# A change to a kernel

A Trainium2 kernel in Tile. Each change is traced through the code before it is run; then its result is given, and at the end why.

## The inputs

From the reference program:

~~~python
D_MODEL = 1024
BATCH = 1
SEQ = 1024
DEPTH = 2
DEC_BATCH = 8
DEC_SEQ = 8
PAST_LEN = 8192
PAGE_SIZE = 128
N_MIXERS = 2
N_A = (DEPTH + 1) // 2
N_B = DEPTH // 2
CONV_A = 3
CONV_B = 31
D_FF = ((8 * D_MODEL // 3 + 255) // 256) * 256
PLE_DIM = 256
RMS_EPS = 1e-6
LN_EPS = 1e-5
kernel_name = "hybrid_shortconv_conformer_decoder_step"
_first_inputs = setup_inputs
_narrow_inputs = setup_inputs
_drawn_inputs = setup_inputs
def setup_inputs(seed: int = 0) -> dict:
    key = jax.random.key(seed)
    ks = iter(jax.random.split(key, 40))
    f32 = jnp.float32
    D = D_MODEL
    def nrm(shape, scale):
        return jax.random.normal(next(ks), shape, f32) * scale
    def gain(shape):
        return 1.0 + nrm(shape, 0.01)
    return {
        "x_prompt": nrm((BATCH, SEQ, D), 1.0),
        "x_sample": nrm((DEC_BATCH, DEC_SEQ, D), 1.0),
        "p_prompt": nrm((DEPTH, BATCH, SEQ, PLE_DIM), 1.0),
        "p_sample": nrm((DEPTH, DEC_BATCH, DEC_SEQ, PLE_DIM), 1.0),
        "state_conv_a": nrm((N_A, DEC_BATCH, CONV_A - 1, D), 1.0),
        "state_conv_b": nrm((N_B, DEC_BATCH, CONV_B - 1, D), 0.5),
        "g_mix": gain((DEPTH, D)),
        "g_ffn": gain((DEPTH, D)),
        "g_ple": gain((DEPTH, D)),
        "g_final": gain((D,)),
        "a_w_in": nrm((N_A, D, 3 * D), D ** -0.5),
        "a_conv": nrm((N_A, CONV_A, D), CONV_A ** -0.5),
        "a_w_out": nrm((N_A, D, D), D ** -0.5),
        "b_w_pw1": nrm((N_B, D, 2 * D), D ** -0.5),
        "b_b_pw1": nrm((N_B, 2 * D), 0.01),
        "b_conv": nrm((N_B, CONV_B, D), CONV_B ** -0.5),
        "b_b_conv": nrm((N_B, D), 0.01),
        "b_ln_g": gain((N_B, D)),
        "b_ln_b": nrm((N_B, D), 0.01),
        "b_w_pw2": nrm((N_B, D, D), D ** -0.5),
        "b_b_pw2": nrm((N_B, D), 0.01),
        "ffn_w_gu": nrm((DEPTH, D, 2 * D_FF), D ** -0.5),
        "ffn_w_down": nrm((DEPTH, D_FF, D), D_FF ** -0.5),
        "ple_w_gate": nrm((DEPTH, D, D), D ** -0.5),
        "ple_w_proj": nrm((DEPTH, PLE_DIM, D), PLE_DIM ** -0.5),
    }
def setup_inputs(seed=0):
    import zlib
    import numpy as np
    out = dict(_first_inputs(seed))
    spreads = {}
    factors = {}
    for name, (base, spread) in spreads.items():
        noise = np.random.default_rng([zlib.crc32(name.encode()), seed]).standard_normal(out[name].shape)
        drawn = base * np.exp(spread * noise) if base else spread * noise
        out[name] = __import__('jax').numpy.asarray(drawn.astype(out[name].dtype))
    for name, factor in factors.items():
        out[name] = (out[name] * factor).astype(out[name].dtype)
    return out
def setup_inputs(seed=0):
    out = dict(_narrow_inputs(seed))
    wider = {'g_mix': 3.67,
     'g_ffn': 8.83,
     'g_ple': 12.0,
     'g_final': 6.4,
     'b_b_pw1': 5.84,
     'b_b_conv': 8.81,
     'b_ln_g': 12.0,
     'b_ln_b': 12.0,
     'b_b_pw2': 11.21}
    for name, times in wider.items():
        mean = out[name].mean()
        out[name] = (mean + times * (out[name] - mean)).astype(out[name].dtype)
    return out
def setup_inputs(seed=0):
    import zlib
    import numpy as np
    out = dict(_drawn_inputs(seed))
    spreads = {}
    factors = {'g_ple': 2.738}
    for name, (base, spread) in spreads.items():
        noise = np.random.default_rng([zlib.crc32(name.encode()), seed]).standard_normal(out[name].shape)
        drawn = base * np.exp(spread * noise) if base else spread * noise
        out[name] = __import__('jax').numpy.asarray(drawn.astype(out[name].dtype))
    for name, factor in factors.items():
        out[name] = (out[name] * factor).astype(out[name].dtype)
    return out
~~~

## The kernel

This version passes the check below. Parts that the changes do not touch are left out, as marked.

~~~python
from collections import deque
from contextlib import ExitStack
import math
import numpy as np
import concourse.bacc as bacc
import concourse.bass as bass
import concourse.tile as tile
from concourse import mybir
from concourse._compat import with_exitstack
from concourse.bass_utils import run_bass_kernel_spmd
F32 = mybir.dt.float32
F32R = mybir.dt.float32r
# ... lines 13 to 15 left out
P = 128
D = 1024
KD = D // P
DFF = 2816
KF = DFF // P
PLE = 256
KP = PLE // P
SEQ = 1024
NS = 8
LS = 8
T = SEQ + NS * LS
CA = 3
CB = 31
HALF = 512
TB = T - HALF
RMS_EPS = 1e-6
LN_EPS = 1e-5
POOL_TAPS = 7
HALF_TILE = 8.0
_V = {}
_nv = 0
for _name, _n in (
    ("g_mix", 2 * KD), ("g_ffn", 2 * KD), ("g_ple", 2 * KD), ("g_final", KD),
    ("a_conv", CA * KD), ("b_b_pw1", 2 * KD), ("b_conv", CB * KD), ("b_b_conv", KD),
    ("b_ln_g", KD), ("b_ln_b", KD), ("b_b_pw2", KD),
):
    _V[_name] = _nv
    _nv += _n
NV = _nv
LA = CA - 1
LB = CB - 1
UA0_COLS = LA + SEQ + NS * (LA + LS)
SMP_A = LA + SEQ
UA_COLS = LB + HALF
UB_COLS = LB + HALF + NS * (LB + LS)
SMP_B = LB + HALF
# ... lines 52 to 58 stand in the diff
WH = KH * P
N_MIX = 4 * KD
N_UNITS_0 = N_MIX + 3 * KF
N_PLE = KD + KP
N_PW1 = 2 * KD
N_UNITS_1 = KD + 3 * KF + KD
N_UNITS = N_UNITS_0 + N_PLE + N_PW1 + KP + N_UNITS_1
class Group:
    def __init__(self, off, n, chunks, base, width):
        self.off, self.n, self.chunks, self.base, self.width = off, n, chunks, base, width
GJ = Group(0, T, [(0, 288), (288, 512), (800, 288)], 224, 1536)
GA = Group(0, HALF, [(0, HALF)], 0, 512)
GB = Group(HALF, TB, [(0, TB // 2), (TB // 2, TB // 2)], HALF - TB // 2, 1024)
GS = Group(0, T, [(0, TH // 2), (TH // 2, TH // 2)], HALF - TH // 2, 1024)
GB1 = Group(HALF, 320, [(0, 320)], 0, 512)
GB2 = Group(HALF + 320, TB - 320, [(0, TB - 320)], 0, 512)
def hidden_order(split):
    starts = np.cumsum([0] + split).tolist()
    ops = [("up", i) for i in range(split[0])]
    for b, n in enumerate(split):
        nxt = range(starts[b + 1], starts[b + 2]) if b + 1 < len(split) else range(0)
        if len(nxt):
            ops.append(("up", nxt[0]))
        ops.append(("down", b, starts[b], n))
        ops += [("up", i) for i in nxt[1:]]
# ... lines 84 to 91 left out
class Paced:
    def __init__(self, engine, fixed, column):
        self.engine, self.fixed, self.column, self.at = engine, fixed, column, 0.0
    def __getattr__(self, name):
        f = getattr(self.engine, name)
        def call(out, *args, **kw):
            if name != "dma_start":
                self.at += self.fixed + self.column * math.prod(out.shape[1:])
            return f(out, *args, **kw)
        return call
    def wait(self, other):
        self.at = max(self.at, other.at)
# ... lines 104 to 108 left out
        self.gpsimd = Paced(nc.gpsimd, 0.05, 0.0022)
        self.sync = nc.sync
class Net:
    RAW, RING = 2, 3
    FIRST = slice(0, 2 * P), slice(2 * P, KD * P)
    def __init__(self, ctx, tc, xT, wall, pT, sa, sb, vecs, yT, sa_p, sa_s, sb_p, sb_s):
        self.ctx, self.tc, self.nc = ctx, tc, Engines(tc.nc)
        self.xT, self.wall, self.pT, self.sa, self.sb, self.vecs = xT, wall, pT, sa, sb, vecs
        self.yT, self.sa_p, self.sa_s, self.sb_p, self.sb_s = yT, sa_p, sa_s, sb_p, sb_s
        first = list(range(N_UNITS_0))
        middle = list(range(N_UNITS_0, N_UNITS_0 + N_PLE + N_PW1))
        proj = list(range(middle[-1] + 1, N_UNITS - N_UNITS_1))
        rest = list(range(N_UNITS - N_UNITS_1, N_UNITS))
        pw1 = middle[-N_PW1:]
        self.order = first + middle + middle[:-N_PW1] + proj[:1] + pw1 + proj[1:] + 2 * rest + rest[-KD:]
        self.raw, self.hi, self.lo = {}, {}, {}
        self.n_raw = self.n_prep = self.blk = 0
# ... lines 126 to 132 stand in the diff
        self.bg = deque()
        self.spare = []
        self.slots = deque(["w"] * self.RING)
        self.shift_late = True
        self.sums_split = True
        self.lanes = [deque(), deque()]
        self.lane_cost = [0.0, HALF_TILE]
        self.pe_later = []
    def wtile(self, name, slot, dtype=F32):
        return self.pw.tile([P, KD * P], dtype, name=name, tag=f"w{slot}", bufs=1)
    def wpair(self):
        i = self.RAW + self.n_conv % self.RING
        self.n_conv += 1
        return self.wtile("whi", i, F32R), self.wtile("wlo", i + self.RING, F32R)
    def fetch_to(self, n):
        while self.n_raw < min(n, self.limit):
            i = self.n_raw % (self.RAW + len(self.spare))
            if i < self.RAW:
                t = self.wtile("wraw", i)
            else:
                t = self.ppl.tile([P, 2, TB], F32, name="wraw2", tag=self.spare[i - self.RAW])
                t = t.rearrange("p a b -> p (a b)")[:, :KD * P]
            self.nc.sync.dma_start(t, self.wall[self.order[self.n_raw]])
            self.raw[self.n_raw] = t
            self.n_raw += 1
    def fetch_first(self, piece):
        for u in range(2):
# ... lines 160 to 162 left out
            self.nc.sync.dma_start(self.raw[u][:, c], self.wall[self.order[u]][:, c])
        self.n_raw = 2
    def prep_first(self, piece):
        nc = self.nc
        for u in range(2):
            if piece == 0:
                self.hi[u], self.lo[u] = self.wpair()
            c = self.FIRST[piece]
            nc.scalar.activation(self.hi[u][:, c], self.raw[u][:, c], AF.Copy)
            (nc.gpsimd if piece else nc.vector).tensor_tensor(
                self.lo[u][:, c], self.raw[u][:, c], self.hi[u][:, c].bitcast(F32), ALU.subtract)
        self.n_prep = 2
    def prep_to(self, n):
        nc = self.nc
        while self.n_prep < min(n, self.limit):
            u = self.n_prep
            self.fetch_to(u + 1)
            raw = self.raw.pop(u)
            kind = self.slots[0]
            self.slots.rotate(-1)
            if kind == "w":
                hi, lo = self.wpair()
            else:
                hi, lo = (
                    self.pX.tile([P, 2, TB], F32R, name=n, tag="C")
                    .rearrange("p a b -> p (a b)")[:, :KD * P] for n in ("whi2", "wlo2"))
            nc.scalar.wait(nc.tensor)
            nc.scalar.activation(hi, raw, AF.Copy)
            if self.order[u] in self.staged:
                nc.sync.dma_start(lo.bitcast(F32), self.staged[self.order[u]])
            else:
                nc.gpsimd.wait(nc.scalar)
                nc.gpsimd.tensor_tensor(lo, raw, hi.bitcast(F32), ALU.subtract)
            self.hi[u], self.lo[u] = hi, lo
            self.n_prep += 1
            self.fetch_to(u + 1 + self.RAW + len(self.spare))
            self.hi.pop(u - len(self.slots), None)
            self.lo.pop(u - len(self.slots), None)
    def stage(self, flush=False):
        nc = self.nc
        if self.stage_slots is None or not flush and nc.tensor.at < self.stage_at:
            return
        self.stage_at = max(self.stage_at + self.STAGE_EVERY, nc.tensor.at - self.STAGE_EVERY / 2)
# ... lines 206 to 208 left out
        if done is not None:
            (u, i), lo = done
            if u not in self.staged:
                self.staged[u] = self.pd.tile([P, KD * P], F32, name=f"dlo{u}")
            nc.scalar.dma_start(self.staged[u][:, i * WH:(i + 1) * WH], lo)
        fetch = self.to_stage and not self.stage_ends
        if self.stage_raw and (len(self.stage_raw) == len(raws) - 2 or not fetch):
            u, raw = self.stage_raw.popleft()
# ... lines 217 to 222 left out
        if fetch:
            u, i = self.to_stage.popleft()
# ... lines 225 to 227 left out
            self.stage_raw.append(((u, i), raw))
    def stage_with(self, his=None, raws=None):
# ... lines 230 to 232 left out
        self.stage_slots, self.stage_at = his and (deque(his), deque(raws)), self.nc.tensor.at
        self.stage_ends = False
    def stage_tiles(self, pool, a, b):
        return [lambda name, dtype, i=i: pool.tile([P, WH], dtype, name=name, tag=f"s{i}", bufs=1) for i in range(a, b)]
    ORDER = "A11", "S2", "S3", "S1", "S4", "A12", "A22"
    ORDER_0 = "A11", "A12", "S2", "S3", "S1", "S4", "A22"
    def pair_fetch(self, i):
        raw = [self.wtile("wraw", k) for k in range(2)]
        self.pairs[i] = {
            n: t[:, c * WH:(c + 1) * WH] for t, n, c in zip(
                (raw[0], raw[0], raw[1], raw[1]), ("A11", "A12", "A21", "A22"), (0, 1, 0, 1))}
        for k, t in enumerate(raw):
            self.nc.sync.dma_start(t, self.wall[N_MIX + 2 * i + k])
    def pair_sums(self, i):
        nc = self.nc
        p = self.pairs[i]
        s = self.pws.tile([P, 4, WH], F32, name="ws", tag="s", bufs=1)
        for k in range(4):
            p[f"S{k + 1}"] = s[:, k]
        for d, a, b, op in ("S1", "A21", "A22", ALU.add), ("S2", "S1", "A11", ALU.subtract), (
                "S4", "A12", "S2", ALU.subtract), ("S3", "A11", "A21", ALU.subtract):
            nc.vector.tensor_tensor(p[d], p[a], p[b], op)
    def pair_cell(self, i, name):
        nc = self.nc
        pool, tag = self.ring[0]
        self.ring.rotate(-1)
        w = pool.tile([P, 2, WH], F32R, name="w7", tag=tag, bufs=1)
        src = self.pairs[i][name]
        nc.scalar.activation(w[:, 0], src, AF.Copy)
        (nc.gpsimd if name[0] == "A" else nc.vector).tensor_tensor(
            w[:, 1], src, w[:, 0].bitcast(F32), ALU.subtract)
        self.cell[i, name] = w
    def product(self, ps, w, xs, ks=range(KD // 2)):
        for k in ks:
            x = xs[k]
            for i, (h, part) in enumerate(((0, 0), (0, 1), (1, 0))):
# ... lines 269 to 274 left out
    def block(self, g, ps, blk, x, first, last):
        u, s = divmod(blk, KD)
        whi = self.hi[u][:, s * P:(s + 1) * P]
        wlo = self.lo[u][:, s * P:(s + 1) * P]
        for i, (w, part) in enumerate(((whi, 0), (whi, 1), (wlo, 0))):
# ... lines 280 to 286 left out
        return self.pps.tile([P, max(g.width, self.PSW)], F32, name="ps", tag="ps")
    def item(self, g, rhs, mid=()):
        ps = self.psum(g)
        for k, x in enumerate(rhs):
            self.prep_to(self.blk // KD + len(self.slots))
            self.block(g, ps, self.blk, x, k == 0, k == len(rhs) - 1)
            self.blk += 1
            self.stage()
            for at, f in mid:
                if at == k:
# ... lines 297 to 299 left out
    def pair(self, g, rhs):
        ps = [self.psum(g) for _ in range(2)]
        self.prep_to(self.blk // KD + len(self.slots))
        for k, x in enumerate(rhs):
            for i in range(2):
                self.block(g, ps[i], self.blk + i * len(rhs) + k, x, k == 0, k == len(rhs) - 1)
        self.blk += 2 * len(rhs)
# ... lines 307 to 313 left out
    def next_bg(self):
        if self.bg:
            return self.bg.popleft()
        live = [i for i in range(2) if self.lanes[i]]
# ... lines 318 to 324 left out
        step = self.lanes[i].popleft()
        self.lane_cost[i] += step[0]
        return step
    def after(self, ahead=None):
        self.later()
        nc = self.nc
        while ahead is not None and max(
                nc.vector.at - ahead, nc.gpsimd.at - ahead - self.POOL_AHEAD) < nc.tensor.at:
# ... lines 333 to 336 left out
    def drain(self):
        while True:
# ... lines 339 to 341 left out
            elif self.pe_later:
# ... lines 343 to 356 left out
    def tmp(self, g, name="t"):
        return self.pt.tile([P, self.TW], F32, name=name, tag="t")[:, :g.n]
    def hs(self, g, j):
        return self.h[j][:, g.off:g.off + g.n]
    def norm_split(self, g, j, gain, by_pool=False):
# ... lines 362 to 365 left out
        if by_pool:
            t = self.tmp(g, "hg")
# ... lines 368 to 373 left out
    def norm_stat(self, g, j, eng=None, sq=None):
        nc = self.nc
        eng = eng or nc.gpsimd
        acc = self.sqacc[:, g.off:g.off + g.n]
        if j == 0:
            nc.scalar.activation(acc, self.hs(g, j), AF.Square)
        else:
            sq = self.tmp(g, "sq") if sq is None else sq
            nc.scalar.activation(sq, self.hs(g, j), AF.Square)
            eng.tensor_tensor(acc, acc, sq, ALU.add)
    def halves(self, g, src):
        if not self.sums_split:
            return [src]
        hi, lo = (
            self.pt.tile([P, self.TW], F32R, name=n, tag="t")[:, :g.n] for n in ("sh", "sl"))
        self.nc.scalar.activation(hi, src, AF.Copy)
        self.nc.vector.tensor_tensor(lo, src, hi.bitcast(F32), ALU.subtract)
        return hi, lo
    def ones_mm(self, ps, parts, c):
        for i, x in enumerate(parts):
            w = self.ones if len(parts) == 1 else self.ones_r
            self.nc.tensor.matmul(ps, w, x[:, c], start=(i == 0), stop=(i == len(parts) - 1))
    def rsqrt(self, v, out, g):
        nc = self.nc
        e = self.tmp(g, "nt")
# ... lines 399 to 401 left out
        nc.vector.scalar_tensor_tensor(out, e, 1.5, out, ALU.add, ALU.mult)
    def sum_p(self, g, parts, use):
        for i, (c, n) in enumerate(g.chunks):
            if not self.PSW:
                ps = self.pps.tile([P, 512], F32, name="st", tag=f"m{i % 2}", bufs=1)[:, :n]
            else:
                ps = self.pps.tile([P, self.PSW], F32, name="ps", tag="ps")[:, :n]
            self.ones_mm(ps, parts, slice(c, c + n))
            use(ps, slice(c, c + n))
    def rms(self, g, begin, end):
        nc = self.nc
        def one():
            self.parts = self.halves(g, self.sqacc[:, g.off:g.off + g.n])
        def two():
            v = self.sqacc if g is GJ else self.tmp(g, "nv")
            self.sum_p(g, self.parts, lambda ps, c: nc.vector.tensor_scalar(
                v[:, c], ps, 1.0 / D, RMS_EPS, ALU.mult, ALU.add))
# ... lines 419 to 422 left out
    def add_h(self, g, j, ps, bias=None):
        h = self.hs(g, j)
        if bias is None:
            self.nc.vector.tensor_tensor(h, ps, h, ALU.add)
        else:
            self.nc.vector.scalar_tensor_tensor(h, ps, bias, h, ALU.add, ALU.add)
    def mixer_a(self, y):
        nc = self.nc
        g = GJ
        r = self.rg(g)
        self.r2 = self.pu0.tile([P, T], F32, name="r2", bufs=1)
        acts = {}
        def up(f):
# ... lines 436 to 439 left out
            t = self.tmp(g)
# ... lines 441 to 448 left out
            if f == 0:
                psb = self.item(g, y, self.rms(g, 1, 4))
                b = self.tmp(g)
# ... lines 452 to 459 left out
            q = self.tmp(g)
            for k in reversed(range(CA)):
                for o, i in ((q[:, :SEQ], u[:, k:k + SEQ]), (smp(q[:, SEQ:]), usm[:, :, k:k + LS])):
                    if k == CA - 1:
                        nc.scalar.activation(o, i, AF.Copy, scale=w[:, k:k + 1])
                    else:
                        nc.vector.scalar_tensor_tensor(o, i, w[:, k:k + 1], o, ALU.mult, ALU.add)
# ... lines 467 to 470 left out
            a = self.pX.tile([P, 2, T], F32R, name="act", tag="X")
            self.split(a, q)
            acts[f] = a
        self.hidden(g, MIX_SPLIT, up, acts, js=MIX_J, last=self.mixer_end)
    def mixer_end(self, i, ps):
        g, j = GJ, MIX_J[i]
        if i == 0:
            self.at_end[0]()
        if i == KD - 2:
            self.at_end[1]()
        if i == KD - 1:
            self.at_end[2]()
        self.add_h(g, j, ps)
        self.hd[j] = self.pd.tile([P, T], F32, name=f"hd{j}")
        self.nc.sync.dma_start(self.hd[j], self.h[j])
        k = j - KH
        pool, tag = self.cells["B22" if i % 2 == 0 else "T1", KH - 2]
        stat = lambda: self.norm_stat(
            g, j, self.nc.vector, sq=i and pool.tile([P, T], F32, name="sq", tag=tag, bufs=1))
        if i == KD - 1:
# ... lines 491 to 505 stand in the diff
        elif i:
            self.op_sums(k + KH - 1)
            self.op_part("T2", k + KH - 1)
# ... lines 509 to 517 stand in the diff
        self.split(x, src, scale)
    def op_first(self, k):
        ya, yb = self.sums[k] = self.tmp(GJ, "ya"), self.tmp(GJ, "yb")
        for name, y, j in ("B11", ya, k), ("B21", yb, k + KH):
            gain = self.vec("g_ffn", j)
            self.op_put(name, k, self.h[j][:, :TH], gain)
            self.nc.scalar.activation(y, self.h[j], AF.Copy, scale=gain)
    def op_sums(self, k):
        ya, yb = self.sums[k]
        lo, up = slice(0, TH), slice(TH, T)
        sub = lambda d, a, b: self.nc.vector.tensor_tensor(d, a, b, ALU.subtract)
        sub(ya[:, lo], ya[:, up], ya[:, lo])
        sub(ya[:, up], yb[:, up], ya[:, up])
        sub(yb[:, up], yb[:, up], ya[:, lo])
    def op_part(self, name, k):
        ya, yb = self.sums[k]
        lo, up = slice(0, TH), slice(TH, T)
        if name == "B22":
            self.op_put(name, k, self.h[k + KH][:, up], self.vec("g_ffn", k + KH))
            return
        if name == "T4":
            self.nc.vector.tensor_tensor(yb[:, lo], yb[:, lo], yb[:, up], ALU.subtract)
        y, c = {"T1": (ya, lo), "T2": (yb, up), "T3": (ya, up), "T4": (yb, lo)}[name]
        self.op_put(name, k, y[:, c])
    def hidden(self, g, split, up, acts, layer=0, gain=None, bg=None, js=range(KD), last=None):
        out = []
        for op in hidden_order(split):
            if op[0] == "up":
                up(op[1])
                continue
            _, b, k0, n = op
            for i, j in enumerate(js):
                ps = self.item(g, [acts[k0 + i] for i in range(n)])
                if last and b == len(split) - 1:
                    last(i, ps)
                    continue
                self.add_h(g, j, ps)
                if b == len(split) - 1:
                    out.append(self.norm_split(g, j, self.vec(gain, layer * KD + j)))
                    self.norm_stat(g, j)
                self.after(bg)
        return out
    def ffn0_up(self, early):
# ... lines 561 to 577 stand in the diff
                return ps[:, GS.base:GS.base + TH]
            def add(d, a, b):
                nc.vector.tensor_tensor(d, a, b, ALU.add)
            def next_weights(m):
# ... lines 582 to 593 stand in the diff
                    ("A11", "B11"), ("A12", "B21"))]
# ... lines 595 to 622 stand in the diff
            nc.scalar.activation(t, t, AF.Silu)
            next_weights(5)
            nc.vector.tensor_tensor(s[:, up], s[:, up], r[:, up], ALU.mult)
            add(s[:, lo], go("A22", "T4"), s[:, lo])
            next_weights(6)
            nc.vector.tensor_tensor(s[:, lo], s[:, lo], r[:, lo], ALU.mult)
# ... lines 629 to 643 stand in the diff
        nc = self.nc
        g = GJ
        out, at = {GA: [], GB: []}, 0
        for b, n in enumerate(DOWN_0):
            last = b == len(DOWN_0) - 1
            loads = []
# ... lines 650 to 656 stand in the diff
                if i > 1 and loads:
                    self.act_split(*loads.pop(0))
                if not last:
                    continue
                if j == 0:
                    swap()
                for q in out:
                    out[q].append(self.norm_split(q, j, self.vec("g_ple", j)))
                self.norm_stat(g, j)
            at += n
        return out[GA], out[GB]
    def ffn(self, g, layer, y, bg=None):
        nc = self.nc
        r = self.rg(g)
        acts = {}
        def up(f):
            t = self.tmp(g)
# ... lines 674 to 690 left out
            acts[f] = a
        return self.hidden(g, FFN_SPLIT, up, acts, layer, "g_ple", bg)
    def load_p(self, g, layer):
        raw = [self.tmp(g, "praw") for _ in range(KP)]
# ... lines 695 to 697 left out
    def split_p(self, g, raw, pool):
        p = [pool.tile([P, 2, self.TW], F32R, name="p", tag="X")[:, :, :g.n] for _ in range(KP)]
# ... lines 700 to 702 left out
    def gate(self, g, ps):
        t = self.tmp(g)
# ... lines 705 to 707 left out
    def ple0(self, g, y, pool, by_pool, mids, bg=None, late=False):
# ... lines 709 to 711 left out
        norm = lambda j: out.append(self.norm_split(g, j, self.vec("g_mix", KD + j), j in by_pool))
        def proj(j, ps):
            nc.vector.tensor_tensor(t[j], ps, t[j], ALU.mult)
            nc.vector.tensor_tensor(self.hs(g, j), self.hs(g, j), t.pop(j), ALU.add)
# ... lines 716 to 718 left out
        held = None
        for op, j in ple_order():
            if op == "gate":
                ps = self.item(g, y, mids.get(j, ()))
# ... lines 723 to 742 left out
    def proj1(self, p, items, bg, each=lambda i: None):
        nc = self.nc
        first, tiles = self.blk, sorted({j for j, _ in items})
        for j in tiles:
            self.pp[j] = self.pd.tile([P, T], F32, name=f"pp{j}")
        for i, (j, g) in enumerate(items):
            self.blk = first + KP * (j - tiles[0])
            ps = self.item(g, p[g])
            t = self.tmp(g)
# ... lines 752 to 758 left out
    def ple1(self, g, y, mids, bg=None, hold=0, last=False):
        nc = self.nc
        def load(j):
            if g is not GA:
                return self.plb[j][:, g.off - HALF:g.off - HALF + g.n]
            t = self.ppl.tile([P, TB], F32, name="pl", tag="pl", bufs=4)[:, :g.n]
            nc.sync.dma_start(t, self.pp[j][:, g.off:g.off + g.n])
            return t
        def add(j, t):
            nc.vector.tensor_tensor(t, t, pl.pop(j), ALU.mult)
            nc.vector.tensor_tensor(self.hs(g, j), self.hs(g, j), t, ALU.add)
            if not last or j < KD - 1:
                self.norm_stat(g, j)
            else:
                self.last_sq = self.tmp(g, "sq")
                nc.scalar.activation(self.last_sq, self.hs(g, j), AF.Square)
            if last:
                nc.scalar.activation(self.hs(g, j), self.hs(g, j), AF.Copy, scale=self.vec("g_final", j))
        pl = {j: load(j) for j in range(2)}
        held, gated = [], []
        for j in range(KD):
            if j + 2 < KD:
                pl[j + 2] = load(j + 2)
            held.append((j, self.item(g, y, mids.get(j, ()))))
            if j >= hold:
                for i, ps in held:
                    gated.append((i, self.gate(g, ps)))
                    if len(gated) > 1:
                        add(*gated.pop(0))
                held = []
                self.after(bg)
        add(*gated.pop())
    def pw1(self, g, y, bg, done=None):
        nc = self.nc
        r = self.rg(g)
        for j in range(KD):
# ... lines 795 to 801 left out
            t = self.tmp(g)
# ... lines 803 to 813 left out
            q = self.tmp(g)
            nc.vector.tensor_tensor(q, psa, r, ALU.mult)
            ba = self.vec("b_b_pw1", j)
            nc.vector.scalar_tensor_tensor(
                u[:, LB:LB + HALF], q[:, :HALF], ba, t[:, :HALF], ALU.add, ALU.mult)
            if g is GA:
                nc.scalar.activation(ub[:, :LB], u[:, HALF:], AF.Copy)
            else:
                ubs = smp(ub[:, SMP_B:])
                nc.vector.scalar_tensor_tensor(
                    ubs[:, :, LB:], smp(q[:, HALF:]), ba, smp(t[:, HALF:]), ALU.add, ALU.mult)
# ... lines 825 to 829 left out
    def conv(self, g, j, done=None):
# ... lines 831 to 837 left out
        lane = self.lanes[j % 2].append
        pool = list(range(1, 1 + POOL_TAPS))
        rest = list(range(1 + POOL_TAPS, CB))
        def begin():
            st["acc"] = self.pm.tile([P, HALF], F32, name="acc", tag=f"m{j % 2}", bufs=1)
# ... lines 843 to 846 left out
        def pool_tap(i):
            k = pool[i]
            pr = self.pc.tile([P, HALF], F32, name="prod", tag="prod" if i else "accp", bufs=2)
# ... lines 850 to 852 left out
            else:
                nc.gpsimd.tensor_tensor(st["pool"], st["pool"], pr, ALU.add)
        def tap(k):
            nc.vector.scalar_tensor_tensor(
                st["acc"], u[:, k:k + HALF], w[:, k:k + 1], st["acc"], ALU.mult, ALU.add)
        def sample_tap(k):
            nc.vector.scalar_tensor_tensor(
                st["sm"], us[:, :, k:k + LS], w[:, k:k + 1], st["sm"], ALU.mult, ALU.add)
# ... lines 861 to 864 left out
        def end():
            nc.vector.tensor_tensor(z, st["acc"], st["pool"], ALU.add)
# ... lines 867 to 873 left out
        for i, k in enumerate(rest):
            if i % 3 == 0 and i // 3 < len(pool):
                lane((0.1, lambda i=i // 3: pool_tap(i)))
            if i == len(rest) - 1 and j:
# ... lines 878 to 890 left out
    def ln_stats(self, g, j):
        nc = self.nc
        z = self.z(g, j)
        if j == 0:
            self.s1, self.s2, self.c = (
                self.pc.tile([P, TB], F32, name=n, tag=n, bufs=1)[:, :g.n] for n in ("s1", "s2", "c"))
# ... lines 897 to 907 left out
        sq = self.tmp(g, "sq")
        nc.scalar.activation(sq, z, AF.Square)
        nc.gpsimd.tensor_tensor(self.s1, self.s1, z, ALU.add)
        nc.gpsimd.tensor_tensor(self.s2, self.s2, sq, ALU.add)
    def ln_factors(self, g, then):
        nc = self.nc
        mu = self.mu = self.pc.tile([P, TB], F32, name="mu", tag="c", bufs=1)[:, :g.n]
        rs = self.rs = self.pc.tile([P, TB], F32, name="rs", tag="rs", bufs=1)[:, :g.n]
# ... lines 916 to 921 left out
        def two():
            v, e = self.tmp(g, "nv"), self.tmp(g, "nm")
# ... lines 924 to 926 left out
            nc.vector.tensor_scalar(v, v, LN_EPS, None, ALU.add)
# ... lines 928 to 930 left out
    def ln_apply(self, g, tiles, out, cost=0.7, by_pool=True):
# ... lines 932 to 942 left out
        def low(j, pool, tag):
            nc.vector.tensor_tensor(out[j][:, 1], self.z(g, j), out[j][:, 0].bitcast(F32), ALU.subtract)
        for i in range(len(tiles) + 2):
            for lag, c, f in ((0, cost, scale), (1, 0.1, act), (2, 0.7, low)):
                if 0 <= i - lag < len(tiles):
                    self.bg.append((c, lambda f=f, t=tiles[i - lag]: f(*t)))
    def pw2(self, g, act, bg=None, mid=()):
        x = [act[j] for j in range(KD)]
        y = []
        for j in range(KD):
            self.add_h(g, j, self.item(g, x, mid if j == 1 else ()), self.vec("b_b_pw2", j))
            y.append(self.norm_split(g, j, self.vec("g_ffn", KD + j)))
# ... lines 955 to 962 left out
    def finish(self, g):
        nc = self.nc
        v, r = self.tmp(g, "nv"), self.rg(g)
        nc.scalar.activation(v[:, 0:1], self.ones[:, 0:1], AF.Abs_reciprocal_sqrt)
        ps = self.psum(GB)[:, :g.n]
        nc.tensor.matmul(ps, self.ones, self.sqacc[:, g.off:g.off + g.n], start=True, stop=False)
        nc.tensor.matmul(ps, self.ones, self.last_sq, start=False, stop=True)
        nc.vector.tensor_scalar(v, ps, 1.0 / D, RMS_EPS, ALU.mult, ALU.add)
        self.rsqrt(v, r, g)
        for j in range(KD):
            h = self.hs(g, j)
            (nc.gpsimd if j % 3 == 2 else nc.vector).tensor_tensor(h, h, r, ALU.mult)
            nc.sync.dma_start(self.yT[j][:, g.off:g.off + g.n], h)
    def run(self):
        nc, tc, ctx = self.nc, self.tc, self.ctx
        def pool(name, c=ctx, side="left", space=None, bufs=1):
            kw = {} if space is None else {"space": space}
            return c.enter_context(tc.tile_pool(name=name, bufs=bufs, side=side, reuse_waits="tile", **kw))
        cst = pool("const")
# ... lines 982 to 988 stand in the diff
        self.sqacc = pst.tile([P, T], F32, name="sqacc")
        self.h = {}
        nc.vector.memset(self.ones, 1.0)
        nc.vector.tensor_copy(self.ones_r, self.ones)
        g0 = slice(_V["g_mix"], _V["g_mix"] + KD)
        nc.sync.dma_start(self.v[:, g0], self.vecs[:, g0])
        for j in range(KD):
            self.h[j] = ph.tile([P, T], F32, name=f"h{j}", tag=f"h{j}")
            nc.sync.dma_start(self.h[j], self.xT[j])
            if j < 2:
                self.fetch_first(j)
            if j == 2:
                nc.sync.dma_start(self.v[:, g0.stop:], self.vecs[:, g0.stop:])
            if j == 4:
                self.fetch_to(self.RING)
        c_x, c_y, c_t, c_u, c_ps, c_st, c_y2 = (ExitStack() for _ in range(7))
        self.TW = self.YW = T
        self.PSW = 0
        self.pYA = None
        self.pd = pool("dram", space=bass.MemoryType.DRAM)
        self.pps = pool("ps_j", c_ps, space=PSUM, bufs=2)
        self.pY = pool("y_j", c_y, side="right", bufs=KD)
# ... lines 1011 to 1017 stand in the diff
        y = []
        for j in range(KD):
            y.append(self.norm_split(GJ, j, self.vec("g_mix", j)))
            if j < 2:
                self.prep_first(j)
            if j == 5:
                self.prep_to(self.RING)
            if j >= self.LAG:
                self.norm_stat(GJ, j - self.LAG, nc.vector)
        for j in range(KD - self.LAG, KD):
            self.norm_stat(GJ, j, nc.vector)
        def last_down():
            c_u.close()
            c_y.close()
            py = pool("y_16", c_y, side="right")
            py2 = pool("y_4", c_y2, side="right")
            free = [(py2, f"z{i}") for i in range(4)] + [(py, f"y{i}") for i in range(2 * KD)]
            self.cells = {(n, k): free.pop(0) for n in ("B11", "T2", "T3", "T1", "B22", "B21") for k in range(KH - 1)}
            self.cells.update({("T4", k): free.pop(0) for k in range(KH - 2)})
            for n, j in ("B11", 0), ("B21", 4), ("T2", 1), ("T3", 5), ("T1", 2), ("B22", 6):
                self.cells[n, KH - 1] = ph, f"h{j}"
        def before_last():
            self.ring = deque([(self.pw, f"w{i}") for i in (4, 7, 2, 5, 3, 6)])
            self.pair_cell(0, "A11")
            self.pair_cell(0, "A12")
        def last_item():
            c_x.close()
            self.pws = pool("w2", c_x)
            for k in (KH - 2, KH - 1):
                self.cells["T4", k] = self.pws, f"y{k}"
            self.ring = deque([(self.pw, f"w{i}") for i in (2, 5, 3, 6)] + [
                (self.pws, f"c{i}") for i in range(4)] + [(self.pw, f"w{i}") for i in (4, 7)])
        def sums(i):
            if i == 0:
                self.pair_sums(0)
                self.pair_cell(0, "S2")
            elif i == 1:
                self.pair_cell(0, "S3")
                self.pair_cell(0, "S1")
            else:
                self.pair_cell(0, "S4")
                self.pair_cell(0, "A22")
        self.at_end = last_down, before_last, last_item, sums
        self.mixer_a(y)
        c_ps.close()
        c_ps = ExitStack()
        self.pps = pool("ps_s", c_ps, space=PSUM, bufs=4)
        self.PSW = GS.width
        p = pool("stage_u", c_st)
        self.stage_with(self.stage_tiles(p, 0, 1), self.stage_tiles(p, 1, 5))
        self.stage_at += self.STAGE_LATE
        py, py2 = self.cells["T3", 0][0], self.cells["B11", 0][0]
        places = [[(py2, f"z{2 * i}"), (py2, f"z{2 * i + 1}")] for i in range(2)]
# ... lines 1071 to 1091 stand in the diff
        c_x.close()
        c_ps.close()
        c_ps = ExitStack()
        self.pps = pool("ps_d", c_ps, space=PSUM, bufs=2)
        self.PSW = 0
        px = pool("x_d", c_x)
        self.places += [[(px, f"x{2 * i}"), (px, f"x{2 * i + 1}")] for i in range(DOWN_0[-1])]
        at = [
            lambda name, dtype, i=i: py.tile([P, T], dtype, name=name, tag=f"y{i}", bufs=1)[:, :WH]
            for i in range(10, 16)]
        self.stage_with(at[:2], at[2:])
        self.stage_at += 2 * self.STAGE_LATE
        c_ya = ExitStack()
        def swap():
            assert not self.to_stage
            self.stage_with()
            c_y2.close()
            c_y.close()
            self.YW = TB
            self.pY = pool("y", side="right", bufs=KD)
            self.pYA = pool("y_a", c_ya, side="right", bufs=KD)
# ... lines 1113 to 1118 left out
        c_m, c_ua, c_p, c_ps = (ExitStack() for _ in range(4))
# ... lines 1120 to 1123 left out
        self.pt = pool("t", bufs=self.T_BUFS)
        self.pps = pool("ps_a0", c_ps, space=PSUM, bufs=6)
        self.PSW = GA.width
        ya = self.ple0(GA, ya, pool("p", c_p, bufs=2), (6,), {
# ... lines 1128 to 1139 left out
        self.pX = pool("x", side="right", bufs=4)
        self.pps = pool("ps_b0", c_ps, space=PSUM, bufs=3)
# ... lines 1142 to 1150 left out
        self.pe_later.append([self.P_LATER, lambda: split(GB)])
        lower, upper = range(KD // 2), range(KD // 2, KD)
        at = np.cumsum([0] + self.NORMS_B).tolist()
        self.proj1(
            p, [(j, g) for g in (GA, GB) for j in lower], self.BG_PROJ1,
            lambda i: [norm(k) for k in range(at[i], at[i + 1])])
# ... lines 1157 to 1164 left out
        self.pps = pool("ps_a", c_ps, space=PSUM, bufs=5)
        self.sm = pool("ps_s", c_ps, space=PSUM).tile([P, 2, NS * LS], F32, name="accs")
# ... lines 1167 to 1182 left out
        self.pps = pool("ps_b", space=PSUM, bufs=4)
        self.PSW = GB.width
        def finals(g, begin, end):
            def queue():
                for j in range(KD):
                    self.bg.append((0.7, lambda j=j: self.final(g, j)))
            return *self.rms(g, begin, end), (end, queue)
# ... lines 1190 to 1192 left out
        for j in range(KD):
            self.pe_later.append([6 + 2 * j, lambda j=j: nc.sync.dma_start(self.plb[j], self.pp[j][:, HALF:])])
# ... lines 1195 to 1202 left out
    RMS_AT = {GJ: (0, 2), GA: (3, 6), GB: (1, 4)}
# ... lines 1204 to 1217 left out
    NORMS_B = [0, 1, 1, 1, 1, 1, 2, 1]
# ... lines 1219 to 1231 left out
_OUTS = {
    "yT": (KD, P, T), "sa_p": (KD, P, LA), "sa_s": (KD, P, NS * LA),
# ... lines 1234 to 1238 left out
def _layout(i):
    f = {k: np.asarray(v) for k, v in i.items()}
    units = []
    def hidden(ups, down, split):
        for op in hidden_order(split):
            if op[0] == "up":
                for w, m in ups:
                    units.append(w[:, m + op[1]])
            else:
                _, _, k0, n = op
                units.append(down[k0:k0 + n].transpose(1, 0, 2, 3).reshape(-1, P, P))
    def ffn(layer):
        gu = _blocks(f["ffn_w_gu"][layer])
        hidden([(gu, 0), (gu, KF)], _blocks(f["ffn_w_down"][layer]), FFN_SPLIT)
# ... lines 1253 to 1257 left out
    for i in range(KF):
        units += [gu[:, i], gu[:, KF + i]]
    for k0, n in zip(np.cumsum([0] + DOWN_0), DOWN_0):
        units.append(down[k0:k0 + n][:, range(KD) if k0 else DOWN_J].transpose(1, 0, 2, 3).reshape(-1, P, P))
    for op, j in ple_order():
        units.append((gate if op == "gate" else proj)[0][:, j])
# ... lines 1264 to 1268 left out
    for j in range(KD):
        units.append(w2[:, j])
# ... lines 1271 to 1273 left out
    def tokens(prompt, sample):
        x = np.concatenate([prompt.reshape(SEQ, -1), sample.reshape(NS * LS, -1)], 0)
        return np.ascontiguousarray(x.T).reshape(-1, P, T)
# ... lines 1277 to 1279 left out
    def cols(v):
        return v.reshape(-1, P).T
# ... lines 1282 to 1295 left out
def kernel(**inputs):
# ... lines 1297 to 1303 left out
    y = np.ascontiguousarray(r["yT"].reshape(D, T).T)
# ... lines 1305 to 1310 left out
~~~

## The check

Each version is built for the chip and then run in the instruction-level simulator with its race detector on. The run must end, and the outputs must be finite and agree with the reference within bounds. A version can fail by a data race, a semaphore race, a deadlock, NaN or inf, wrong values, a read of memory that it has not written, or a refusal by the build. The simulator fills memory that was never written with NaN and refuses most reads of bytes that still belong to an earlier tile. Tile gives a tile its slot at its first write; tiles of one tag take their slots in the order in which the code first writes them, while other ready work may be reordered; a deadlock over slots is found when the kernel is built. The race detector takes semaphore waits and drains, with what follows from them, as order. Queue order serves between TensorE's matmuls and transposes, except in the row-tile case below; on another engine it does not order a compute instruction's write after an earlier compute instruction's read, whatever the distance. It also counts as data races, when nothing orders them, two engines on one PSUM bank and 32-partition quadrant, reads included; two matmuls from different row tiles of one tiling mode into one bank and quadrant; and two Pool instructions in which different Q7 cores both read or both write the same 16 partitions, the cores being counted from each operand's start partition. A wait on an engine's compute instruction covers its earlier compute instructions. Most reads of SBUF or PSUM bytes last written under another tensor's name are refused, padding included.

## Change 1, to the kernel above

~~~diff
--- before.py
+++ after.py
@@ -52,7 +52,7 @@
 FFN_SPLIT = [3, 2, 2, 3, 3, 3, 3, 3]
 MIX_SPLIT = [3, 5]
 MIX_J = [0, 4, 1, 5, 2, 6, 3, 7]
-DOWN_J = [3, 0, 1, 5, 2, 6, 4, 7]
+DOWN_J = [0, 1, 3, 7, 5, 2, 6, 4]
 DOWN_0 = [3, 4, 4, 4, 4, 3]
 TH = T // 2
 KH = KD // 2
@@ -126,7 +126,7 @@
         self.limit = N_MIX
         self.n_conv = 0
         self.pairs, self.cell = {}, {}
-        kept = [u for i, u in enumerate(rest[:-KD]) if i < KD or i % 5 not in (2, 4)]
+        kept = [u for i, u in enumerate(rest) if not KD <= i < KD + 3 * KF or i % 2]
         self.to_stage = deque((u, i) for u in middle + proj + kept for i in range(2))
         self.staged, self.staging, self.stage_raw = {}, None, deque()
         self.stage_slots, self.stage_at, self.stage_ends = None, 0.0, False
@@ -491,15 +491,12 @@
             self.op_first(k)
             self.at_end[3](0)
             self.op_sums(k)
-            stat()
             self.op_part("T2", k)
             self.at_end[3](1)
             self.op_part("T3", k - 1)
             self.op_part("T3", k)
             self.at_end[3](2)
-            for n in ("T1", "B22", "T4"):
-                for m in (k - 1, k):
-                    self.op_part(n, m)
+            self.stats.append(stat)
             return
         if i % 2:
             self.op_first(k)
@@ -509,9 +506,16 @@
             if i < KD - 2:
                 for n in ("T3", "T1", "B22", "T4"):
                     self.op_part(n, k + KH - 1)
-        stat()
+        if i == KD - 2:
+            self.stats.append(stat)
+        else:
+            stat()
         if i == KD - 3:
             self.pair_fetch(0)
+    def op_late(self, names):
+        for n in names:
+            for k in (KH - 2, KH - 1):
+                self.op_part(n, k)
     def op_put(self, name, k, src, scale=None):
         pool, tag = self.cells[name, k]
         x = self.right[name, k] = pool.tile([P, 2, TH], F32R, name="y7", tag=tag, bufs=1)
@@ -561,17 +565,21 @@
         nc = self.nc
         g, lo, up = GJ, slice(0, TH), slice(TH, T)
         r = self.rg(g)
-        self.parts = [self.pt.tile([P, T], F32R, name=n, tag="t") for n in ("sh", "sl")]
         def halves():
+            self.parts = [self.pt.tile([P, T], F32R, name=n, tag="t") for n in ("sh", "sl")]
             nc.scalar.activation(self.parts[0], self.sqacc, AF.Copy)
             nc.vector.tensor_tensor(self.parts[1], self.sqacc, self.parts[0].bitcast(F32), ALU.subtract)
         (_, _), (_, factors) = self.rms(g, 0, 0)
         for f in range(KF):
+            early(f, 0)
             if f == 0:
                 self.pair_fetch(1)
             if f == KF - 1:
                 self.stage_ends = True
-            t, s = self.tmp(g), self.tmp(g, "s")
+            if f:
+                t, s = self.tmp(g), self.tmp(g, "s")
+            else:
+                t, s = (self.ph.tile([P, T], F32, name=n, tag=f"h{j}") for n, j in (("t", 3), ("s", 7)))
             def go(a, b):
                 ps = self.psum(GS)
                 self.product(ps, self.cell.pop((f, a)), [self.right[b, k] for k in range(KH)])
@@ -582,12 +590,13 @@
                 i = f + 1
                 if i == KF:
                     return
-                m -= 2
-                if m == 0:
+                when = ((1, 0), (2, 3), (3, 5), (4, 6), (5, 7)) if f else ((2, 0), (3, 3), (4, 7))
+                if m == when[0][0]:
                     self.pair_sums(i)
-                for n in {1: self.ORDER[:3], 2: self.ORDER[3:5], 3: self.ORDER[5:6], 4: self.ORDER[6:]}.get(m, ()):
-                    self.pair_cell(i, n)
-                if m == 4 and i + 1 < KF:
+                for (_, a), (at, b) in zip(when, when[1:]):
+                    for n in self.ORDER[a:b] if at == m else ():
+                        self.pair_cell(i, n)
+                if m == when[-1][0] and i + 1 < KF:
                     self.pair_fetch(i + 1)
             if f == 0:
                 two = [(self.psum(GS), self.cell.pop((f, a)), [self.right[b, k] for k in range(KH)]) for a, b in (
@@ -595,28 +604,34 @@
                 for ks in (range(KH - 1), range(KH - 1, KH)):
                     for ps, w, x in two:
                         self.product(ps, w, x, ks)
+                for stat in self.stats:
+                    stat()
                 for c in lo, up:
                     nc.scalar.activation(t[:, c], two[0][0][:, GS.base:GS.base + TH], AF.Copy)
                 add(t[:, lo], two[1][0][:, GS.base:GS.base + TH], t[:, lo])
+                self.op_late(["T1"])
             else:
                 nc.scalar.activation(t[:, lo], go("A11", "B11"), AF.Copy)
             next_weights(0)
             add(t[:, up], go("S2", "T2"), t[:, lo] if f else t[:, up])
             if f == 0:
+                self.op_late(["B22"])
+            next_weights(1)
+            early(f, 1)
+            add(s[:, lo], go("S3", "T3"), t[:, up])
+            early(f, 2)
+            if f == 0:
+                self.op_late(["T4"])
                 halves()
-            next_weights(1)
-            add(s[:, lo], go("S3", "T3"), t[:, up])
             next_weights(2)
             q = go("S1", "T1")
-            if f == 0:
-                factors()
             add(t[:, up], q, t[:, up])
             add(s[:, up], q, s[:, lo])
             next_weights(3)
-            if f == KF - 1:
-                early()
             add(t[:, up], go("S4", "B22"), t[:, up])
             next_weights(4)
+            if f == 0:
+                factors()
             if f:
                 add(t[:, lo], go("A12", "B21"), t[:, lo])
             nc.vector.tensor_tensor(t, t, r, ALU.mult)
@@ -629,15 +644,20 @@
             nc.vector.tensor_tensor(t, t, s, ALU.mult)
             self.ad[f] = self.pd.tile([P, T], F32, name=f"ad{f}")
             nc.sync.dma_start(self.ad[f], t)
-    def act_load(self, queue, t=None):
+    def act_tile(self):
+        self.acts.append([pool.tile([P, T], F32R, name="act", tag=tag, bufs=1) for pool, tag in self.places.popleft()])
+    def act_first(self, i):
+        self.act_tile()
+        self.act_split(i, self.first_acts[i])
+    def act_load(self):
         f = len(self.acts)
-        low, high = (pool.tile([P, T], F32R, name="act", tag=tag, bufs=1) for pool, tag in self.places.popleft())
-        t = t or self.tmp(GJ, "ta")
-        queue.dma_start(t, self.ad[f])
-        self.acts.append((high, low))
-        return t
+        self.act_tile()
+        t = self.tmp(GJ, "ta")
+        self.nc.scalar.dma_start(t, self.ad[f])
+        return f, t
     def act_split(self, f, t):
-        high, low = self.acts[f]
+        low, high = self.acts[f]
+        self.acts[f] = high, low
         self.nc.scalar.activation(high, t, AF.Copy)
         self.nc.vector.tensor_tensor(low, t, high.bitcast(F32), ALU.subtract)
     def ffn0_down(self, swap):
@@ -650,7 +670,7 @@
             for i in range(KD):
                 j = i if b else DOWN_J[i]
                 if not last and i < DOWN_0[b + 1]:
-                    loads.append((len(self.acts), self.act_load(nc.scalar)))
+                    loads.append(self.act_load())
                 if b == len(DOWN_0) - 2 and j == KD - 3:
                     self.stage_ends = True
                 self.add_h(g, j, self.item(g, self.acts[at:at + n]))
@@ -982,7 +1002,7 @@
         self.v = cst.tile([P, NV], F32, name="vecs_sb")
         self.ones = cst.tile([P, P], F32, name="ones")
         self.ones_r = cst.tile([P, P], F32R, name="ones_r")
-        ph = pool("h")
+        ph = self.ph = pool("h")
         self.pw = pool("w")
         pst = pool("stat")
         self.r = pst.tile([P, T], F32, name="r")
@@ -1011,7 +1031,7 @@
         self.pt = pool("t_j", c_t, bufs=4)
         self.pX = pool("x_j", c_x, bufs=5)
         self.pu0 = pool("u0", c_u, bufs=2)
-        self.hd, self.ad, self.right, self.sums = {}, {}, {}, {}
+        self.hd, self.ad, self.right, self.sums, self.stats = {}, {}, {}, {}, []
         warm = self.pps.tile([P, 512], F32, name="st", tag="m0", bufs=1)[:, :P]
         for _ in range(self.WARM):
             nc.tensor.matmul(warm, self.ones, self.ones, start=True, stop=True)
@@ -1071,21 +1091,31 @@
         places += [[(py, f"y{2 * i}"), (py, f"y{2 * i + 1}")] for i in range(5)]
         self.places = deque(places[i % len(places)] for i in range(KF - DOWN_0[-1]))
         self.acts = []
-        def early():
-            self.n_raw = self.n_prep = N_MIX + 2 * KF
-            self.blk = self.n_raw * KD
-            self.limit = len(self.order)
-            self.n_conv += 2
-            self.fetch_to(self.n_raw + self.RAW)
-            t = [self.act_load(nc.sync, i == 2 and ph.tile([P, T], F32, name="ta", tag="h7"))
-                 for i in range(DOWN_0[0])]
-            self.prep_to(self.n_raw - self.RAW + 1)
-            for f in range(DOWN_0[0]):
-                self.act_split(f, t[f])
-            for j in range(KD):
-                self.h[j] = ph.tile([P, T], F32, name=f"h{j}", tag=f"h{j}")
-            for j in DOWN_J:
-                nc.sync.dma_start(self.h[j], self.hd[j])
+        def early(f, at):
+            if f == KF - 2 and at == 0:
+                for i in range(DOWN_0[0]):
+                    t = ph.tile([P, T], F32, name="ta", tag=f"h{(3, 7)[i]}") if i < 2 else self.sqacc
+                    self.first_acts.append(t)
+                    nc.sync.dma_start(t, self.ad[i])
+            if f < KF - 1:
+                return
+            if at == 0:
+                self.n_raw = self.n_prep = N_MIX + 2 * KF
+                self.blk = self.n_raw * KD
+                self.limit = len(self.order)
+                self.n_conv += 2
+                self.fetch_to(self.n_raw + self.RAW)
+                self.prep_to(self.n_prep + 1)
+            elif at == 1:
+                self.act_first(0)
+            else:
+                for i in range(1, DOWN_0[0]):
+                    self.act_first(i)
+                for j in range(KD):
+                    self.h[j] = ph.tile([P, T], F32, name=f"h{j}", tag=f"h{j}")
+                for j in DOWN_J:
+                    nc.sync.dma_start(self.h[j], self.hd[j])
+        self.first_acts = []
         self.ffn0_up(early)
         self.stage_with()
         c_st.close()
~~~

### Trace

1. The hunks in order.
- `DOWN_J` is reordered; it feeds `_layout`, the first down block and the `h` reloads.
- `kept` stages other unit numbers.
- `mixer_end` defers the stats of i=6 (j=3) and i=7 (j=7), and T1, B22, T4 for k=2,3, into `self.stats` and `op_late`.
- `ffn0_up`: `parts` is allocated inside `halves`; t, s of f=0 move to `ph` tags h3, h7; `early(f, at)` has three points; the `next_weights` schedule moves; `factors` moves after S4.
- `act_tile`, `act_first`, `act_load`, `act_split` are reshaped.
- `self.ph` and `self.stats` are created.
- `early` loads ad[0..2] into h3, h7 and `sqacc` at f=20, and does the rest at f=21.

2. `DOWN_J`: both the old and new lists are permutations of 0..7. The units come from `down[k0:k0+n][:, range(KD) if k0 else DOWN_J]`, and `j = i if b else DOWN_J[i]` picks the target, so weights and targets move together.

3. `kept`: `rest` has 8+66+8=82 units. Old kept: 8 plus 40 of i=8..73, 48 in all. New: 8+33+8=49. With middle 26 and proj 2, the queue grows from 152 to 154 halves. Could `assert not self.to_stage` in `swap` fire? That rests on the pacing of `stage`, whose body is partly left out; two extra entries in 154 are small, but the lines do not settle it. The content of a `dlo` tile is per unit, so staging the last eight changes no value.

4. Deferred stats: does the lambda keep its j? `mixer_end` is called per i, so g, j, i, pool and tag are private. stat(3) writes sq to the slot of cell (B22,2), stat(7) to that of (T1,2). Both run in f=0 before `self.op_late(["T1"])` and `op_late(["B22"])`, so each tag's sq tile is written and read first.

5. h3 and h7 reuse at f=0. Readers of h[3]: its op_first copies at i=6/7 and the hd store, then stat(3). t's first write, `nc.scalar.activation(t[:, c], ...)`, follows the stats loop. Readers of h[7]: op_first, the store, stat(7), and B22 k=3 through `self.h[k + KH][:, up]`. s is first written at `add(s[:, lo], go("S3", "T3"), t[:, up])`, after `op_late(["B22"])`. Tile makes each wait for the slot's release, the store included.

6. Within `op_late(["B22"])`, k=2 reads h[6] and writes its own cell; k=3 then writes tag h6. k=2 comes first, so h[6] is read before its slot is taken. T1 k=3 goes to h2, whose last reader, stat(2), ran at i=4.

7. Tag "t" has four slots in `t_j`. Live at entry to f=0: ya, yb of k=2 and k=3, exactly four. Does anything ask for a fifth before they end? t and s are now in `ph`; `parts` are first written in `halves`, after `op_late(["T4"])`, the last reader of `sums`. Then `nt` in `factors`, then t, s of f=1. No cycle arises.

8. Operand timing at f=0: A11 with B11, A12 with B21, S2 with T2, and S3 with T3 use cells made in `mixer_end`; T1 is put before S1, B22 before S4, T4 before A22. `sqacc` is complete before `halves`, and r before `nc.vector.tensor_tensor(t, t, r, ALU.mult)`.

9. Cell ring of ten: w2,w5,w3,w6,c0,c1,c2,c3,w4,w7, with pair 0's A11, A12 in w4, w7 as numbers 0 and 1. Number n reuses the slot of n-10.
- f=0, m=3: A11,S2,S3 of pair 1 take c1,c2,c3, fresh. m=4: S1,S4,A12,A22 take w4,w7,w2,w5, held by A11,A12,S2,S3 of pair 0, all already multiplied.
- f=1, m=2: w3,w6,c0, pair 0's S1,S4,A22, finished. m=3: c1,c2, its own A11,S2, finished; m=4: c3, S3; m=5: w4, S1, both finished.
- The `zip` covers indices 0..7 in both schedules. `pair_fetch(i + 1)` follows the last cell, and sums at m=1 find the fetch of the previous f. No written cell is still to be read.

10. f=21, early at 0 is now before any product of f=21. Its cells are numbers 147..153: c1,c2,c3,w4,w7,w2,w5. `prep_to` takes slot 2 + n_conv%3 with n_conv = 32+2 = 34, so tags w3 and w6. Those held S4 and A12 of f=20, which are complete. n_raw = 32+44 = 76 is even, so raws go to w0, w1, last read by cells made during f=20. The suspicion of overwriting a live cell closes on these numbers.

11. Early at f=20: ta tiles in h3, h7 follow f=0's t, s, whose last access is the ad[0] store or earlier. `sqacc` was last read within `factors` at f=0, and its next write is `norm_stat` in the last down block, after `act_split(2)`. `first_acts` is set before `ffn0_up`. The ad stores 0..2 were written long before.

12. Act slots: the places are z0,z1 / z2,z3 / y0,y1. `free` gives B11 k=0..2 z0..z2, and T2 k=0..2 z3,y0,y1. act 0 is split after the S2 product, acts 1 and 2 after S3; these operands are spent. `act_split` swaps (low, high) to (high, low) once per f; at f=21 and in the down loop every act is split once before its block, since loads at i=0..3 pop at i=2..5.

13. h reloads at f=21, after S3: h0 (B11), h1 (T2), h3 and h7 (ta, split already), h5 (T3) have their readers issued. h2 (T1), h6 (B22), h4 (B21) have products still ahead: could the sync queue block them? S1, S4 and A12 need cells made at f=20, right operands already present, and PSUM freed by vector adds and the A11 copy. None needs a sync load queued behind those three. The new list puts them in release order h5,h2,h6,h4, so they unblock one after another. The ad[21] store merely follows them.

14. `act_load` issues on scalar and returns (f, t), which `self.act_split(*loads.pop(0))` unpacks; f is taken before `act_tile` appends. All operands stay F32 in and F32R out, as legal as before, and shapes [P,2,TH] and [P,T] have equal bytes.

15. Forecast: no printed line shows a fault. The riskiest new access is t and s of f=0 in h3, h7, closed by the stats loop and `op_late(["B22"])` preceding their first writes; the early conversion is closed by tags w3, w6 being free. What remains open is the staging assert, with its pacing partly unseen, and slot order on the sync queue. A pass is expected.

Verdict before the run: it passes the check (chance of passing: 79 in 100).

### Result

The version passed the check. It also gave the right result on a Trainium2 chip.

## Why change 1 passed

A near version deadlocked:

~~~text
DeadlockException: Deadlock detected!
Tile t_3118 (needed by I-3170, InstActivation from kernel.py::100) is waiting for a slot of tag 'h3' of pool 'h' (bufs=1); all of that tag's slots are held by h3_90.
Tile ps_3262 (needed by I-3263, InstMatmult from kernel.py::100) is waiting for a slot of tag 'ps' (without tag= or offset=, a tile's tag is its name) of pool 'ps_s' (bufs=4); all of that tag's slots are held by ps_3120, ps_3121, ps_3185, ps_3217.
Tile wraw_3338 (needed by I-3340, InstDMACopy from kernel.py::245) is waiting for a slot of tag 'w0' of pool 'w' (bufs=1); all of that tag's slots are held by wraw_3114.
[cut]
~~~

From that version to this one:

~~~diff
--- before.py
+++ after.py
@@ -605,9 +605,9 @@
                     for ps, w, x in two:
                         self.product(ps, w, x, ks)
+                for stat in self.stats:
+                    stat()
                 for c in lo, up:
                     nc.scalar.activation(t[:, c], two[0][0][:, GS.base:GS.base + TH], AF.Copy)
                 add(t[:, lo], two[1][0][:, GS.base:GS.base + TH], t[:, lo])
-                for stat in self.stats:
-                    stat()
                 self.op_late(["T1"])
             else:
~~~

The easiest place to break is the move of f=0's `t` and `s` into one-slot tags: `self.ph.tile([P, T], F32, name=n, tag=f"h{j}")` with j=3 and 7. The deferred lambdas in `self.stats` still read `h[3]` and `h[7]`, and `op_late(["B22"])` still reads `h[7]`. A tag with `bufs=1` gives `t` its slot only after every access of the old h3 tile, and `tc.manual_schedule()` around this kernel keeps each engine in the written order, so the deferred read on ScalarE must come before `t`'s first write, `nc.scalar.activation(t[:, c], ...)`. This version runs `for stat in self.stats: stat()` just before that write, and writes `s` only after `op_late(["B22"])`.

The near version ran the same loop after `add(t[:, lo], ...)`. Its message says `t_3118`, needed by activation I-3170, waits for tag 'h3', held by `h3_90`. The message does not name the reader that kept it held; the two versions differ only in the place of the stats loop, whose one read of `h[3]` is the square in the deferred stat, written later in the near version's code. The waits on 'ps' and on 'w0' likely follow from it. That a slot is given at first write comes from the check's statement; what decides the deadlock is that `tc.manual_schedule()` keeps the written order on ScalarE, where the read that must free h3 then stands behind the write waiting for it; the message agrees with it.

The trace in hindsight. The forecast was right. Step 5 decided it: the stats loop precedes `t`'s first write, and `op_late(["B22"])` precedes that of `s`.

Step 5 is false in "its op_first copies at i=6/7": `op_first` runs only at odd i, so `h[3]` is copied at i=7 alone.

Step 6 is false in "h2, whose last reader, stat(2), ran at i=4": `op_first(2)` reads `h[2]` at i=5. Both reads still precede the reuse in f=0.

The pass settles the doubts left open: the staging assert in step 3 did not fire, and the sync-queue order in step 13 did not block. Step 3 rested on left-out lines of `stage`.

To carry over. When a tile is moved into a one-slot tag whose earlier tile has deferred readers, and `tc.manual_schedule()` fixes the written order, check that the code issues every such reader on the engine of the new tile's first write before that write; otherwise Tile finds a slot deadlock while building.
